# A change to a kernel

A Trainium2 kernel in raw Bass. Each change is traced through the code before it is run; then its result is given, and at the end why.

## The inputs

From the reference program:

~~~python
D_MODEL = 1024
BATCH = 1
SEQ = 256
DEPTH = 2
HEAD_DIM = 64
N_SB_HEADS = 12
SB_WIDTH = N_SB_HEADS * HEAD_DIM
N_MEM_HEADS = 4
MEM_WIDTH = N_MEM_HEADS * HEAD_DIM
MEM_TOKENS = 256
MIX_WIDTH = SB_WIDTH + MEM_WIDTH
POOL_WINDOWS = (2, 4, 8, 16)
N_POOL_GROUPS = len(POOL_WINDOWS)
POOL_WIDTH = SB_WIDTH
POOL_GROUP = POOL_WIDTH // N_POOL_GROUPS
D_FF = -(-8 * D_MODEL // (3 * 256)) * 256
SB_BLOCK = 128
N_A_LAYERS = DEPTH // 2
N_B_LAYERS = DEPTH - N_A_LAYERS
EPS = 1e-6
DEPTH_2 = 1
N_HEADS_A = 8
N_IDX_HEADS = 8
IDX_DIM = 32
TOPK_TOKENS = 256
N_HEADS_B = 8
N_KV_GROUPS_B = 2
HEADS_PER_GROUP = N_HEADS_B // N_KV_GROUPS_B
CMP_BLOCK = 32
CMP_STRIDE = 16
CMP_HIDDEN = 128
SLC_BLOCK = 64
N_SLC_BLOCKS = 16
WINDOW = 512
FORCED_SCORE = 1.0e4
N_BUCKETS = 32
MAX_DISTANCE = 128
D_FF_2 = 4 * D_MODEL
Q_BLOCK_A = 128
Q_BLOCK_B = 64
W_QA = N_HEADS_A * HEAD_DIM
W_KA = HEAD_DIM
W_VA = HEAD_DIM
W_QI = N_IDX_HEADS * IDX_DIM
W_KI = IDX_DIM
W_WI = N_IDX_HEADS
def setup_inputs(seed=0):
    out = dict(first_inputs(seed))
    for name, value in second_inputs(seed + 1).items():
        if name != "x":
            out[name + "_2"] = value
    return out
def setup_inputs(seed=0):
    import zlib
    import numpy as np
    out = dict(_drawn_inputs(seed))
    spreads = {}
    factors = {'mem_norm': 8.0,
     'kv_norm': 2.841,
     'b_norm_mix': 4.897,
     'norm_mix_2': 3.283,
     'cmp_pe_k_2': 8.0,
     'cmp_pe_v_2': 3.078,
     'norm_mlp_2': 3.141,
     'norm_final_2': 2.727}
    for name, (base, spread) in spreads.items():
        noise = np.random.default_rng([zlib.crc32(name.encode()), seed]).standard_normal(out[name].shape)
        drawn = base * np.exp(spread * noise) if base else spread * noise
        out[name] = __import__('jax').numpy.asarray(drawn.astype(out[name].dtype))
    for name, factor in factors.items():
        out[name] = (out[name] * factor).astype(out[name].dtype)
    return out
~~~

## The kernel

This version passes the check below. Parts that the changes do not touch are left out, as marked.

~~~python
import math
from contextlib import ExitStack
import numpy as np
import concourse.bass as bass
from concourse import mybir
S = 256
D = 1024
P = 128
KC = D // P
FF1 = 2816
FF2 = 4096
SB = 768
# ... lines 13 to 26 left out
JOBS = [("in", 4, 2, "dve"), ("mem_a", 2, 1, "act"), ("mem_b", 2, 1, "act"), ("a_out", 4, 2, "dve"),
        ("a_gu", 22, 11, "dve"), ("a_down", 11, 2, "dve"), ("kv", 6, 3, "act"), ("q", 4, 2, "dve"),
        ("b_out", 4, 2, "dve"), ("b_gu", 22, 11, "dve"), ("b_down", 11, 2, "dve"), ("front", 6, 3, "act"),
        ("cmp_k", 1, 0, ""), ("front_rest", 1, 1, "act"), ("cmp_v", 1, 0, ""), ("front_a", 2, 1, "act"),
        ("gates", 8, 4, "act"), ("branch_b", 2, 2, "dve"),
        ("branch_a", 2, 2, "dve"), ("out2", 4, 2, "dve"), ("up2", 16, 8, "dve"), ("down2", 16, 2, "dve")]
U0, G0, EMPTIED_BY, PAIR = {}, {}, [], []
# ... lines 34 to 49 left out
def emptied(g, engine):
    return EMPTIED_BY[:g + 1].count(engine)
# ... lines 52 to 61 left out
def build(nc, A):
    fp32, f32r, i32 = mybir.dt.float32, mybir.dt.float32r, mybir.dt.int32
    ACT, ALU, AX = mybir.ActivationFunctionType, mybir.AluOpType, mybir.AxisListType
    ctx = ExitStack()
    with ctx:
# ... lines 67 to 146 left out
        ps = ctx.enter_context(nc.psum_tensor("ps", [P, 8, 512], fp32))
# ... lines 148 to 152 left out
        s_gact, s_gdve = sem("groups_emptied_act"), sem("groups_emptied_dve")
# ... lines 154 to 166 left out
        s_qk, s_qkc = sem("qk_transposed"), sem("qk_copied")
        s_lg, s_m, s_e, s_p = sem("logits"), sem("row_max"), sem("exps"), sem("probs")
# ... lines 169 to 178 left out
        s_clr = sem("cmp_logits_read")
        s_uarg, s_tanh = sem("gelu_arg"), sem("gelu_tanh")
        s_clg, s_clm, s_cex, s_cp, s_cpt, s_cptc = (sem(n) for n in ("cmp_logits", "cmp_shifted", "cmp_exps",
            "cmp_probs", "cmp_probsT", "cmp_probsT_copied"))
        s_gb, s_ix, s_rl, s_ac = (sem(n) for n in ("head_gates", "index_products", "index_relu",
# ... lines 184 to 207 left out
        def bank(b, lo=0, hi=512):
            return ps[:, b, lo:hi]
        def both(t, cols, lo, n=512):
# ... lines 211 to 234 left out
        cmx, csum, crec = (tiny[:, 32 + 16 * n:48 + 16 * n] for n in range(3))
        gb = tiny[:, 80:128]
# ... lines 237 to 254 left out
        pc_v = pc[:, :].rearrange("p (h n) -> p h n", h=16)[:, :, 0:15]
# ... lines 256 to 278 left out
        def _(sp):
# ... lines 280 to 327 left out
            for j in range(2):
                load(U0["front_a"] + j, 0, A["front"][j * P:(j + 1) * P, :])
# ... lines 330 to 341 left out
        def _(pool):
# ... lines 343 to 396 left out
            pool.wait_ge(s_gact, emptied(G0["front"] + 1, "act"))
            copied(X_KC, C_KC + HD, -HD, HD)
            copied(X_VC, C_VC + HD, -HD, HD)
            pool.wait_ge(s_gact, emptied(G0["front"] + 2, "act"))
# ... lines 401 to 403 left out
            pool.wait_ge(s_gact, emptied(G0["front_rest"], "act"))
            copied(X_KW, C_KW + HD, -HD, HD)
            pool.wait_ge(s_sel, 1)
            for h in range(8):
                if h == 6:
                    pool.wait_ge(s_m, A0["nsa"] + 16)
                for T, (lo, hi) in enumerate(CAUSAL):
                    b0 = 384 * h + TABLE_J0 + 128 * T
                    ins = nc.gpsimd.tensor_tensor(sel_strip(h, lo, hi), strip[:, b0:b0 - (hi - lo):-1], sel[:, lo:hi],
                                                  ALU.add)
# ... lines 414 to 418 left out
        def _(act):
# ... lines 420 to 422 left out
            def link(ins):
                chain[0] += 1
                ins.then_inc(s_act, 1)
                act.wait_ge(s_act, chain[0])
# ... lines 427 to 452 left out
            def enter_norm(norm, prev, set_, dsts, following, rows_first=False, squares_first=False):
# ... lines 454 to 459 left out
                act.wait_ge(s_gdve, emptied(G0[prev], "dve"))
# ... lines 461 to 464 left out
                act.wait_ge(s_gdve, emptied(G0[prev] + 1, "dve"))
# ... lines 466 to 492 left out
            def empty_group(g, view, norm, func=ACT.Copy, hi=512):
# ... lines 494 to 496 left out
                ins.then_inc(s_gact, 1)
# ... lines 498 to 539 left out
            def q_copy(k, dst, b, scale):
                act.wait_ge(s_qk, k)
                A_(dst, bank(b), ACT.Copy, scale=scale).then_inc(s_qkc, 1)
# ... lines 543 to 569 left out
            def corrections(job, counted, bs, b_of):
                if not isinstance(b_of, int) or b_of >= 2:
                    act.wait_ge(s_gdve, emptied(G0[job] - 1, "dve") + b_of - 1)
# ... lines 573 to 631 left out
            def sb_softplus(p):
                if p == 0:
                    for e in range(2):
                        act.wait_ge(s_abs, e + 1)
                        v = sb_half(sbE, 0, e)
                        link(A_(v, v, ACT.Exp))
# ... lines 638 to 718 left out
            split_hi(U0["front_a"])
# ... lines 720 to 725 left out
            split_hi(U0["front_a"] + 1)
            act.wait_ge(s_gact, emptied(G0["front_rest"], "act"))
            A_(gb.rearrange("p (t n) -> p t n", t=2), both(front, W_FRONT, C_GB, 24), ACT.Exp, scale=-1.0)\
# ... lines 729 to 743 left out
            front_block("front_a", 0, U0["front_a"] + 2, 0)
            q_copy(11, ch(TT, 14, 2), 7, 1.0)
            act.wait_ge(s_clm, 1)
            A_(pc_v, pc_v, ACT.Exp).then_inc(s_cex, 1)
# ... lines 748 to 751 left out
            n, a0 = len(CAUSAL_PAIRS), A0["nsa"]
            for p in range(n + 3):
                if p >= 4 and p % 2 == 0:
                    for end in ends_of(p - 4):
                        pair_hi(end, s_pv, a0 + 2 * p - 4)
                if 2 <= p < n + 2:
                    act.wait_ge(s_pv, a0 + 2 * p - 6)
                    for e in range(2):
                        act.wait_ge(s_pt, a0 + 2 * p - 3 + e)
# ... lines 761 to 763 left out
                if p < n:
                    for e in range(2):
                        a = a0 + 2 * p + e
# ... lines 767 to 782 left out
            act.wait_ge(s_gact, emptied(G0["gates"] + 3, "act"))
# ... lines 784 to 831 left out
        def _(dve):
            V = nc.vector
            chain = [0]
            def link(ins):
                chain[0] += 1
                ins.then_inc(s_dve, 1)
                dve.wait_ge(s_dve, chain[0])
# ... lines 839 to 848 left out
            def inverse_rms(name, tile=None):
# ... lines 850 to 852 left out
                link(V.scalar_tensor_tensor(v, ssq[:, 0:2][:, at], EPS, ssq[:, 2:4][:, at], ALU.add, ALU.add))
                link(V.tensor_scalar(y.bitcast(i32), v.bitcast(i32), -0.5, float(0x5F3759DF), ALU.mult, ALU.add))
                link(V.scalar_tensor_tensor(g, v, -0.5, y, ALU.mult, ALU.mult))
                for step in range(3):
                    link(V.tensor_tensor(e, g, y, ALU.mult))
                    ins = V.scalar_tensor_tensor(y, e, 1.5, y, ALU.add, ALU.mult)
                    if step < 2:
                        ins.then_inc(s_dve, 1)
                        chain[0] += 1
                        link(V.scalar_tensor_tensor(g, e, 1.5, g, ALU.add, ALU.mult))
# ... lines 863 to 881 left out
            def add_to_x(name, units, nb):
                half_done(name, nb, units)
                if name in ("a_down", "b_down"):
                    for T in range(2):
                        v = tok(x_sb, D, T)[:, 512 * nb:512 * nb + 512]
                        ins = V.scalar_tensor_tensor(v, bank(2 * PAIR[G0[name] + nb] + T), rst[name[0] + "_ffn"][:, T:T + 1], v,
                                                     ALU.mult, ALU.add)
# ... lines 889 to 891 left out
                V.tensor_tensor(v, v, pair_banks(PAIR[G0[name] + nb]), ALU.add).then_inc(s_gdve, 1)
# ... lines 893 to 921 left out
            def mem_max(stage, h):
                dve.wait_ge(s_lg, A0[stage] + h + 1)
                V.tensor_reduce(m_max[h], bank(MEM_L[h // 2] + h % 2).rearrange("p (t n) -> p t n", t=2),
                                AX.X, ALU.max, negate=True).then_inc(s_m, 1)
            def mem_norm(stage, h):
                dve.wait_ge(s_e, A0[stage] + h + 1)
                link(V.reciprocal(m_rec[h], m_sum[h]))
# ... lines 929 to 939 left out
            link(V.memset(cw[:, 60:80], 0.0))
            dve.wait_ge(s_idn, 2)
            V.tensor_tensor(stack, ident[0:60, 0:30], ident[0:60, 30:60], ALU.add).then_inc(s_stk, 1)
# ... lines 943 to 985 left out
            dve.wait_ge(s_gdve, emptied(G0["in"] + 1, "dve"))
            dve.wait_ge(s_blank, N_BLANK)
            def window_sum(dst, src, c0, w):
                link(V.tensor_tensor(dst[:, c0:, w - 1:], src[:, c0:, w - 1:], src[:, c0:, w // 2 - 1:S + PAD - w // 2],
                                     ALU.add))
# ... lines 991 to 1042 left out
            def gated_dve(name, done, norm):
                def body(bs, i, entry=False):
# ... lines 1045 to 1054 left out
                    V.tensor_tensor(slices(t), quad_banks(bs % 2, 0, S), slices(c_), ALU.add).then_inc(s_gdve, 1)
                    dve.wait_ge(s_gdve, emptied(G0[name] - 1, "dve") + b_of + 1)
# ... lines 1057 to 1109 left out
            def sb_plus(p, heads=(0, 1)):
                for e in heads:
# ... lines 1112 to 1114 left out
                    V.scalar_tensor_tensor(sb_half(sbL, p, e), bank(SB_BANK[p % 3] + e, 0, 384), 0.0,
                                           sb_half(sbE, p, e), ALU.max, ALU.add).then_inc(s_sbl, 1)
# ... lines 1117 to 1164 left out
            link(inverse_rms("mix2"))
# ... lines 1166 to 1169 left out
            def x2_assemble(n):
                dve.wait_ge(s_x2t, n + 1)
                for par in range(2):
                    for g in range(2):
# ... lines 1174 to 1180 left out
                        ins = V.tensor_tensor(dst, src, pe_, ALU.add)
# ... lines 1182 to 1186 left out
            x2_assemble(0)
            x2_assemble(1)
            x2_lo(0)
            split_lo(U0["front_rest"], n=8 * 192)
            x2_lo(1)
            split_lo(U0["cmp_v"])
            dve.wait_ge(s_gact, emptied(G0["front"] + 2, "act"))
            V.tensor_scalar(wi.rearrange("p (t n) -> p t n", t=2), both(front, W_FRONT, C_WI, 8), (8 * 32) ** -0.5, None,
                            ALU.mult).then_inc(s_wi, 1)
            split_lo(U0["front_a"])
            def index_sum(h):
                dve.wait_ge(s_rl, h + 1)
                dve.wait_ge(*((s_ac, h) if h else (s_wi, 1)))
                for T, (lo, hi) in enumerate(CAUSAL):
                    r = pt[:, 512 * (h % 2) + lo:512 * (h % 2) + hi]
                    s_ = sc[:, lo:hi]
                    w = wi[:, 8 * T + h:8 * T + h + 1]
                    if h == 0:
                        ins = V.tensor_scalar(s_, r, w, None, ALU.mult)
                    else:
                        ins = V.scalar_tensor_tensor(s_, r, w, s_, ALU.mult, ALU.add)
                ins.then_inc(s_ac, 1)
            index_sum(0)
            index_sum(1)
            index_sum(2)
            index_sum(3)
            split_lo(U0["front_a"] + 1)
            dve.wait_ge(s_gbe, 1)
            link(V.tensor_scalar(gb, gb, -NEG, 1.0, ALU.min, ALU.add))
            V.reciprocal(gb, gb).then_inc(s_gb, 1)
            dve.wait_ge(s_hid, 1)
            link(V.tensor_copy(ga1, bank(7, 0, 60)))
            link(V.tensor_tensor(ga2, ga1, ga1, ALU.mult))
            link(V.tensor_scalar(ga2, ga2, 0.044715, 1.0, ALU.mult, ALU.add))
            link(V.tensor_tensor(ga2, ga2, ga1, ALU.mult))
            V.tensor_scalar(ga2, ga2, float(np.sqrt(2.0 / np.pi)), -40.0, ALU.mult, ALU.max).then_inc(s_uarg, 1)
            index_sum(4)
            index_sum(5)
            dve.wait_ge(s_tanh, 1)
            link(V.tensor_scalar(gth, gth, 1.0, None, ALU.add))
            link(V.reciprocal(gth, gth))
            V.tensor_tensor(gel, gth, ga1, ALU.mult).then_inc(s_gel, 1)
            index_sum(6)
            index_sum(7)
            n, a0 = len(CAUSAL_PAIRS), A0["nsa"]
            replaced = 0
            def top_found():
                if replaced:
                    dve.wait_ge(s_dve, replaced)
                for T, (lo, hi) in enumerate(CAUSAL):
                    ins = V.max(top8[:, 8 * T:8 * T + 8], sc[:, lo:hi])
                return marked(ins)
            def top_taken(found):
                dve.wait_ge(s_dve, found)
                for T, (lo, hi) in enumerate(CAUSAL):
                    ins = V.match_replace(sc[:, lo:hi], top8[:, 8 * T:8 * T + 8], sc[:, lo:hi], TAKEN)
                return marked(ins)
            dve.wait_ge(s_strip, 32)
            dve.wait_ge(s_ac, 8)
            for T, (lo, hi) in enumerate(CAUSAL):
                ins = V.tensor_tensor(sc[:, lo:hi], sc[:, lo:hi], caus[:, 256 * T:256 * T + hi - lo], ALU.add)
            ins.then_inc(s_cau, 1)
            split_lo(U0["gates"])
            split_lo(U0["gates"] + 1)
            dve.wait_ge(s_clg, 1)
            for T in range(2):
                for odd in range(2):
                    v = pc[:, 256 * T:256 * T + 256].rearrange("p (h z n) -> p h z n", h=4, z=2)[:, :, odd, 0:15]
                    at = (8 + odd) * 384 + 224 + 128 * T
                    b_ = strip[:, at:at + 1]
                    b_ = bass.AP(b_.tensor, b_.offset, [b_.ap[0], [768, 4], [-16, 15]])
                    src = bank(5 + odd, 60 * T, 60 * T + 60).rearrange("p (h n) -> p h n", h=4)
                    ins = V.tensor_tensor(v, src, b_, ALU.add)
            ins.then_inc(s_clr, 1)
            dve.wait_ge(s_clr, 1)
            def per_row(t):
                return bass.AP(t.tensor, t.offset, [t.ap[0], [1, 16], [0, 15]])
            link(V.tensor_reduce(cmx, pc_v, AX.X, ALU.max))
            link(V.tensor_scalar(cmx, cmx, -1.0e20, None, ALU.max))
            V.tensor_tensor(pc_v, pc_v, per_row(cmx), ALU.subtract).then_inc(s_clm, 1)
# ... lines 1267 to 1281 stand in the diff
                    for end in ends:
                        pair_lo(end, his=ends[-1][0] + 1)
                if p < n:
                    u = CAUSAL_PAIRS[p]
                    for e in range(2):
                        a = a0 + 2 * p + e
                        if p >= 2:
# ... lines 1289 to 1303 stand in the diff
                        replaced = top_taken(found)
                if p == 1:
                    split_lo(U0["gates"] + 2)
                if p in GATE_SPLIT_LO:
                    split_lo(U0["gates"] + GATE_SPLIT_LO[p])
                if p < n:
                    inverted = []
                    for e in range(2):
                        dve.wait_ge(s_e, a0 + 2 * p + e + 1)
                        inverted.append(marked(V.reciprocal(rrec[e], rsum[e])))
                    for e in range(2):
                        dve.wait_ge(s_dve, inverted[e])
                        for T, (lo, hi) in enumerate(CAUSAL):
                            v, r = prob_of(p, e, lo, hi), rrec[e][:, T:T + 1]
                            if u["gate"] is None:
                                ins = V.tensor_scalar(v, v, r, None, ALU.mult)
                            else:
                                g = 24 * T + u["gate"] + e
                                ins = V.tensor_scalar(v, v, r, gb[:, g:g + 1], ALU.mult, ALU.mult)
                        ins.then_inc(s_p, 1)
                if p in TOP_STEPS:
                    replaced = top_taken(found)
                if p == max(TOP_STEPS):
                    dve.wait_ge(s_dve, replaced)
                    V.tensor_scalar(sel[:, 0:384], sc[:, 0:384], TAKEN, NEG, ALU.not_equal, ALU.mult).then_inc(s_sel, 1)
            gv = gates[:, :].rearrange("p (t n) -> p t n", t=2)
            split_lo(U0["branch_a"])
            split_lo(U0["branch_a"] + 1)
            dve.wait_ge(s_mm, U0["branch_b"] + 2)
            dve.wait_ge(s_sig, 1)
            for nb in range(2):
                v = gv[:, :, D + 512 * nb:D + 512 * nb + 512]
                V.tensor_tensor(v, v, pair_banks(PAIR[G0["branch_b"] + nb]), ALU.mult).then_inc(s_gdve, 1)
            split_lo(U0["out2"])
            dve.wait_ge(s_sig, 2)
            for nb in range(2):
                half_done("branch_a", nb, 2)
                va = gv[:, :, 512 * nb:512 * nb + 512]
                vb = gv[:, :, D + 512 * nb:D + 512 * nb + 512]
                V.tensor_tensor(va, va, pair_banks(PAIR[G0["branch_a"] + nb]), ALU.mult).then_inc(s_gdve, 1)
                dve.wait_ge(s_gdve, emptied(G0["branch_a"] + nb, "dve"))
                V.tensor_tensor(va, va, vb, ALU.add).then_inc(s_mx, 1)
                if nb:
                    split_lo(U0["out2"] + 1)
                transposed_lo(SET["branches"], [(None, a_hi, a_lo)], (2 * nb, 2 * nb + 1))
            rest("out2", 4)
            enter_norm("mlp2", "out2", 4, "mlp2", [(GCOL["norm_mlp_2"], a_hi, a_lo)], "up2")
            dve.wait_ge(s_rst, NORM["mlp2"] + 1)
            link(V.tensor_tensor(rms2, rst["mlp2"], rst["mlp2"], ALU.mult))
            def up2(bs, i, qs=(0, 1)):
                b_of = bs + 2 * i
                for q in qs:
                    split_lo(U0["up2"] + 2 * bs + 2 + q, i)
                dve.wait_ge(s_cor, 22 + b_of + 1)
                if not isinstance(b_of, int) or b_of >= 2:
                    dve.wait_ge(s_hhi, 22 + b_of - 1)
                t = slot(mlp_a, bs % 2)
                V.tensor_tensor(slices(t), quad_banks(bs % 2, 0, S), slices(slot(mlp_b, bs % 2)), ALU.add).then_inc(s_gdve, 1)
                dve.wait_ge(s_gdve, emptied(G0["up2"] - 1, "dve") + b_of + 1)
                V.scalar_tensor_tensor(t, t, 0.0, t, ALU.max, ALU.mult).then_inc(s_gh, 1)
                dve.wait_ge(s_hhi, 22 + b_of + 1)
                cols = bass.ds(1024 * bs + 2048 * i, 1024)
                V.tensor_tensor(h_lo[:, cols], t, h_hi[:, cols].bitcast(fp32), ALU.subtract).then_inc(s_hlo, 1)
            up2(0, 0, (1, 2))
            up2(1, 0, (1,))
            with dve.Fori(0, 2) as i:
                up2(2, i)
                up2(3, i)
            up2(6, 0)
            up2(7, 0)
            rest("down2", 16)
            dve.wait_ge(s_gfin, 32)
            def last_add(T, n):
                dve.wait_ge(s_last, 2 * T + n + 1)
                lo, hi = LAST_COLUMNS[T][n]
                src = bank(4, 0, 256)
                if n < 2:
                    hi, src = lo + 512, bank(2 * PAIR[G0["down2"] + n] + T)
                else:
                    dve.wait_ge(s_xadd, 2 * T + n)
                v = tok(x_sb, D, T)[:, lo:hi]
                V.scalar_tensor_tensor(v, src, rms2[:, T:T + 1], v, ALU.mult, ALU.add).then_inc(s_xadd, 1)
# ... lines 1386 to 1390 left out
            def last_mean(T):
                n = len(LAST_COLUMNS[T]) - 1
                dve.wait_ge(s_ssq, NORM["final2"] + 2 * T + n)
                if T:
                    V.scalar_tensor_tensor(var[:, 1:2], last_sum(1, 0), EPS, last_sum(1, 1), ALU.add, ALU.add)\
                        .then_inc(s_mean, 1)
                else:
                    V.tensor_scalar(var[:, 0:1], last_sum(0, 0), EPS, None, ALU.add).then_inc(s_mean, 1)
            def last_rows(T):
# ... lines 1400 to 1403 left out
                link(V.tensor_scalar(e, last_sum(T, n), var[:, T:T + 1], -0.5, ALU.add, ALU.mult))
                dve.wait_ge(s_root, T + 1)
                link(V.reciprocal(g, g))
                link(V.scalar_tensor_tensor(e, e, g, g, ALU.mult, ALU.mult))
                V.scalar_tensor_tensor(y, e, 1.5, g, ALU.add, ALU.mult).then_inc(s_rst, 1)
# ... lines 1409 to 1422 left out
        def _(pe):
# ... lines 1424 to 1427 left out
            def pair_free(g, q):
                before = [h for h in range(g) if q in PAIRS[h]]
                if before:
                    e = EMPTIED_BY[before[-1]]
                    pe.wait_ge(s_gact if e == "act" else s_gdve, emptied(before[-1], e))
# ... lines 1433 to 1532 left out
            def normed(set_):
                seen = set()
                def need(c):
                    if c // 2 not in seen:
                        seen.add(c // 2)
# ... lines 1538 to 1547 left out
            def x_flips(prev, nb):
                def call():
                    pe.wait_ge(s_gdve, emptied(G0[prev] + nb, "dve"))
# ... lines 1551 to 1651 left out
            def mem_logits(stage, p, qT, mkT):
                for T in range(2):
                    for e in range(2):
# ... lines 1655 to 1657 left out
                        if T:
                            ins.then_inc(s_lg, 1)
# ... lines 1660 to 1686 left out
            pe.wait_ge(s_gact, emptied(G0["mem_a"], "act"))
            two_chunks(5, mem_keys(0))
            memory_piece(1)
            pe.wait_ge(s_qkc, 1)
# ... lines 1691 to 1764 left out
            def blocks_loop(name, bs, i):
# ... lines 1766 to 1768 left out
                else:
                    pe.wait_ge(s_gdve, emptied(G0[name] - 1, "dve") + b_of - 1)
# ... lines 1771 to 1793 left out
            def b_round(r):
                pe.wait_ge(s_gact, emptied(G0["kv"] + 1, "act"))
# ... lines 1796 to 1808 left out
            def query_rows():
                pe.wait_ge(s_qkc, 2)
# ... lines 1811 to 1885 left out
            pe.wait_ge(s_qkc, 5)
            pe.wait_ge(s_neg, 1)
            pe.wait_ge(s_idr, 1)
            pe.wait_ge(s_gdve, emptied(G0["q"], "dve"))
# ... lines 1890 to 1903 left out
            for p in range(5):
                sb_sums(p)
                if p == 1:
                    pe.wait_ge(s_gdve, emptied(G0["q"] + 1, "dve"))
# ... lines 1908 to 1945 left out
            def cmp_flips():
                pe.wait_ge(s_gact, emptied(G0["front"] + 1, "act"))
# ... lines 1948 to 1974 left out
            def index_products(four):
                if four:
                    pe.wait_ge(s_rl, 4)
                    pe.wait_ge(s_gact, emptied(G0["front_rest"], "act"))
                else:
                    pe.wait_ge(s_gact, emptied(G0["front"] + 2, "act"))
# ... lines 1981 to 1994 left out
            def index_inputs():
                pe.wait_ge(s_gact, emptied(G0["front"] + 2, "act"))
# ... lines 1997 to 2005 left out
                    MM(ps[32 * q:32 * q + 32, 7, 0:30], w2[:, 32 * (q % 2):32 * (q % 2) + 32], gel[:, 0:30],
                       start=True, stop=True)
                for g in range(2):
                    for q in range(4):
                        ins = MM(ps[32 * q:32 * q + 32, 7, P + HD * g:P + HD * g + HD], cw[:, 30 + 15 * g:62 + 15 * g],
                                 w2[:, HD:2 * HD], start=True, stop=True)
                ins.then_inc(s_cmpp, 1)
            def q_head(slot0, h, T):
                return TT[64 * (h % 2):64 * (h % 2) + 64, S * (slot0 + h // 2) + P * T:S * (slot0 + h // 2) + P * T + P]
            def cmp_logits():
                pe.wait_ge(s_cmpc, 1)
                pe.wait_ge(s_qkc, 9)
                for T in range(2):
                    for h in range(8):
                        c0 = 60 * T + 15 * (h // 2)
                        r = slice(64 * (h % 2), 64 * (h % 2) + 64)
                        ins = MM(bank(5 + h % 2, c0, c0 + 15), q_head(4, h, T),
                                 kcmpT[r, 15 * (h // 4):15 * (h // 4) + 15], start=True, stop=True)
                ins.then_inc(s_clg, 1)
            def cmp_transposes():
                pe.wait_ge(s_cp, 1)
                pe.wait_ge(s_qkc, 12)
                for hh in range(2):
                    for T in range(2):
                        ins = nc.tensor.transpose(bank(6, S * hh + P * T, S * hh + P * T + P),
                                                  pc[:, S * T + P * hh:S * T + P * hh + P], ident[:, :])
                ins.then_inc(s_cpt, 1)
            def front_a_piece(n):
                us, g = U0["front_a"] + n // 4, G0["front_a"]
                if n == 0:
                    group_free(g)
                if n % 4 == 0:
                    pe.wait_ge(s_lo, us + 1)
                ins = mult_pieces(us, [(n, 2 * PAIR[g], 512, 512 * (n % 4))], AH, 0, KC - 1)
                if n % 4 == 3:
                    ins.then_inc(s_mm, 1)
            def gate_piece(n):
                u, k = n // 4, n % 4
                us, g = U0["gates"] + u, G0["gates"] + u // 2
                if n % 8 == 0:
                    group_free(g)
                if k == 0:
                    pe.wait_ge(s_lo, us + 1)
                ins = mult_pieces(us, [(4 * (u % 2) + k, 2 * PAIR[g], 512, 512 * k)], AH, 0, KC - 1)
                if k == 3:
                    ins.then_inc(s_mm, 1)
            for b in range(3):
                group_free(G0["front"] + b)
                for q in range(2):
                    block_unit(U0["front"] + 2 * b + q, 0, q, G0["front"] + b, AH,
                               before={(0, 0): {2: x_flips("b_down", 1)}, (2, 0): {2: cmp_flips, 3: cmp_flips_exchanged}}.get((b, q)),
                               need=normed("mix2") if b == 0 else None)
            cmp_products(0)
            group_free(G0["front_rest"])
            block_unit(U0["front_rest"], 0, 0, G0["front_rest"], AH, wd=192, nk=8, before={4: index_inputs})
            pe.wait_ge(s_x2p, 2)
            pe.wait_ge(s_qkc, 7)
            index_products(0)
            cmp_products(1)
            pe.wait_ge(s_rl, 1)
            front_a_piece(0)
            front_a_piece(1)
            cmp_hidden()
            index_products(1)
            front_a_piece(2)
            pe.wait_ge(s_rl, 5)
            queries(6, C_QB)
            front_a_piece(3)
            front_a_piece(4)
            pe.wait_ge(s_rl, 6)
            queries(5, C_QB + 256)
            cmp_kv()
            front_a_piece(5)
            pe.wait_ge(s_rl, 8)
            keys(4, C_KS, X_KS, 5)
            front_a_piece(6)
            cmp_logits()
            front_a_piece(7)
            keys(7, C_KW, X_KW, 6)
            pe.wait_ge(s_idr, 1)
# ... lines 2086 to 2092 stand in the diff
                    return MM(logits_of(p, e, T), q_head(u["q"], u["head"] + e, T),
                              TT[64 * e:64 * e + 64, k0:k0 + P * (T + 1)], start=True, stop=True)
                if p % 2 == 0:
                    product(0, 1).then_inc(s_lb, 1)
                    product(1, 0)
                    product(1, 1).then_inc(s_lg, 1)
                    product(0, 0).then_inc(s_lg, 1)
                else:
                    product(0, 0)
                    product(1, 0)
                    product(0, 1).then_inc(s_lg, 1)
                    pe.wait_ge(s_lb, p // 2 + 1)
                    product(1, 1).then_inc(s_lg, 1)
            def pair_transposes(p):
                pe.wait_ge(s_ptc, a0 + 2 * p - 4)
                for e in range(2):
                    pe.wait_ge(s_p, a0 + 2 * p + e + 1)
                    for c in range(3):
                        ins = nc.tensor.transpose(bank(TB + e, P * c, P * c + P), prob_of(p, e, P * c, P * c + P),
                                                  ident[:, :])
                    ins.then_inc(s_pt, 1)
            def pair_values(p):
                u = CAUSAL_PAIRS[p]
                o, v = u["out"], [tok(front, W_FRONT, T)[:, u["v"]:u["v"] + HD] for T in range(2)]
                pe.wait_ge(s_ptc, a0 + 2 * p - 2)
                if p % 2 == 0:
                    pe.wait_ge(s_olo, o)
                outs = [out_of(o)[64 * e:64 * e + 64] for e in range(2)]
                if u["cmp"]:
                    for e in range(2):
                        h = u["head"] + e
                        q0 = 32 * (h % 4)
                        MM(outs[e], vcmp[q0:q0 + 15, HD * (h // 4):HD * (h // 4) + HD],
                           pct[q0:q0 + 15, S * (h // 4):S * (h // 4) + S], start=True, stop=False)
                for e in range(2):
                    MM(outs[e], v[0], probT_of(p, e)[:, 0:S], start=u["first"] and not u["cmp"], stop=False)
                for e in range(2):
# ... lines 2130 to 2143 stand in the diff
            queries(7, C_QA + 256)
            gate_piece(5)
            cmp_transposes()
            gate_piece(6)
            gate_piece(7)
            pair_logits(2)
            pair_logits(3)
            pe.wait_ge(s_cptc, 1)
            pe.wait_ge(s_qkc, 13)
            for p in range(0, n, 2):
                pair_transposes(p)
                gate_piece(8 + 2 * p)
                pair_transposes(p + 1)
                for k in range(3):
                    gate_piece(9 + 2 * p + k)
                pair_values(p)
                pair_values(p + 1)
                if p + 4 < n:
                    pair_logits(p + 4)
                    pair_logits(p + 5)
            pe.wait_ge(s_olo, O0["dsa"])
            pe.wait_ge(s_m, a0 + 2 * n)
            wide_job("branch_b", 2, MH, c0=4)
            pe.wait_ge(s_olo, O0["dsa"] + 4)
            def mix_flips(nb):
                def call():
                    pe.wait_ge(s_mx, nb + 1)
                    flips(lambda T: tok(gates, 2 * D, T), (2 * nb, 2 * nb + 1))
                return call
            def a_columns(j, nb, ks=(0, 1)):
                return mult_pieces(U0["branch_a"] + j, [(2 * j + k, 2 * PAIR[G0["branch_a"] + nb], 512, D * k + 512 * nb)
                                                        for k in ks], MH, 0, 3)
            group_free(G0["branch_a"])
            pe.wait_ge(s_lo, U0["branch_a"] + 1)
            a_columns(0, 0)
            pe.wait_ge(s_lo, U0["branch_a"] + 2)
            a_columns(1, 0).then_inc(s_half, 1)
            group_free(G0["branch_a"] + 1)
            a_columns(0, 1).then_inc(s_mm, 1)
            a_columns(1, 1, (0,))
            mix_flips(0)()
            a_columns(1, 1, (1,)).then_inc(s_mm, 1)
            wide_job("out2", 4, AH, before={0: {3: mix_flips(1)}}, need=normed("branches"), inside=x_flips("out2", 0))
            first_block("up2", "mlp2", "out2")
            blocks_loop("up2", 1, 0)
            with pe.Fori(0, 3) as i:
                blocks_loop("up2", 2, i)
                blocks_loop("up2", 3, i)
            wide_job("down2", 16, HH, need=lambda c: pe.wait_ge(s_hlo, 22 + c // 4 + 1), by_tile=True)
def distance_buckets():
    n = np.arange(512 - TABLE_J0)
    large = 16 + (np.log(np.maximum(n, 1).astype(np.float32) / np.float32(16)) / np.float32(math.log(128 / 16)) * np.float32(16)).astype(np.int32)
    of = np.where(n < 16, n, np.minimum(large, 31))
    return [(int(np.flatnonzero(of == k)[0]), int(np.flatnonzero(of == k)[-1]) + 1) for k in range(32)]
BUCKETS = distance_buckets()
FIRST_PARTS = (0, 1024, 512, 1536)
B_ROUNDS = [("k", 0), ("k", 2), ("k", 4), ("m", 0)]
SB_BANK = (6, 0, 4)
MEM_L = (6, 4)
MEM_OUT = {0: 6, 1: 4, 8: 6, 9: 4}
CAUSAL = ((0, 128), (128, 384))
LAST_ROWS = (((0, 640), (640, 1024)), ((0, 384), (384, 704), (704, 1024)))
LAST_COLUMNS = (((0, 512), (512, 1024)), ((0, 512), (512, 768), (768, 1024)))
GROUP_PARTS = ((slice(0, P), 0, 0), (slice(0, 64), 1, 2 * P), (slice(64, P), 1, 3 * P + 64), (slice(0, P), 2, 5 * P + 64))
GROUP_BLOCKS = (((0, 0), (1, 2 * P)), ((0, P), (1, 3 * P), (2, 5 * P)), ((1, 4 * P), (2, 6 * P)))
def units_of(o0, chunk0, heads):
    out = []
    for h, branches in enumerate(heads):
        for n, b in enumerate(branches):
            end = h % 2 == 1 and n == len(branches) - 1
            out.append({"bias": None, "sel": False, "gate": None, "cmp": False, "head": h, "first": n == 0,
                        "last": n == len(branches) - 1, "pair": (o0 + h // 2, h % 2 == 0 and n == 0),
                        "end": (o0 + h // 2, chunk0 + h // 2) if end else None, **b})
    return out
CAUSAL_PAIRS = []
for _h in range(0, 8, 2):
    _out = O0["nsa"] + _h // 2
    CAUSAL_PAIRS += [
        {"head": _h, "bias": 8 + _h, "gate": 8 + _h, "sel": False, "cmp": True, "q": 4,
         "k": (12 + _h // 4, 13 - _h // 4),
# ... lines 2224 to 2310 left out
~~~

## The check

Each version is built for the chip and then run in the instruction-level simulator with its race detector on. The run must end, and the outputs must be finite and agree with the reference within bounds. A version can fail by a data race, a semaphore race, a deadlock, NaN or inf, wrong values, a read of memory that it has not written, or a refusal by the build. The simulator fills memory that was never written with NaN and refuses most reads of bytes that still belong to an earlier tile.

## Change 1, to the kernel above

~~~diff
--- before.py
+++ after.py
@@ -1267,15 +1267,14 @@
             dve.wait_ge(s_cau, 1)
             for _k in range(TOPS_AHEAD):
                 replaced = top_taken(top_found())
-            def cmp_norm():
-                dve.wait_ge(s_cex, 1)
-                link(V.tensor_reduce(csum, pc_v, AX.X, ALU.add))
-                link(V.tensor_scalar(csum, csum, 1.0e-30, None, ALU.max))
-                link(V.reciprocal(crec, csum))
-                dve.wait_ge(s_gb, 1)
-                link(V.tensor_tensor(crec.rearrange("p (t n) -> p t n", t=2), crec.rearrange("p (t n) -> p t n", t=2),
-                                     gb.rearrange("p (t n) -> p t n", t=2)[:, :, 0:8], ALU.mult))
-                V.tensor_tensor(pc_v, pc_v, per_row(crec), ALU.mult).then_inc(s_cp, 1)
+            dve.wait_ge(s_cex, 1)
+            link(V.tensor_reduce(csum, pc_v, AX.X, ALU.add))
+            link(V.tensor_scalar(csum, csum, 1.0e-30, None, ALU.max))
+            link(V.reciprocal(crec, csum))
+            dve.wait_ge(s_gb, 1)
+            link(V.tensor_tensor(crec.rearrange("p (t n) -> p t n", t=2), crec.rearrange("p (t n) -> p t n", t=2),
+                                 gb.rearrange("p (t n) -> p t n", t=2)[:, :, 0:8], ALU.mult))
+            V.tensor_tensor(pc_v, pc_v, per_row(crec), ALU.mult).then_inc(s_cp, 1)
             for p in range(n + 3):
                 if p >= 4 and p % 2 == 0:
                     ends = ends_of(p - 4)
@@ -1289,15 +1288,13 @@
                             dve.wait_ge(s_pt, a - 3)
                         if u["sel"]:
                             dve.wait_ge(s_selb, u["bias"] + e + 1)
-                        dve.wait_ge(s_lg, a0 + 2 * (p if p < 2 else p | 1) + 2)
+                        dve.wait_ge(s_lg, a0 + 2 * (p | 1) + 2)
                         for T, (lo, hi) in enumerate(CAUSAL):
                             b0 = 384 * (u["bias"] + e) + TABLE_J0 + 128 * T
                             b_ = sel_strip(u["bias"] + e, lo, hi) if u["sel"] else strip[:, b0:b0 - (hi - lo):-1]
                             ins = V.tensor_tensor_reduce(prob_of(p, e, lo, hi), logits_of(p, e, T), b_, -1.0, -NEG,
                                                          ALU.add, ALU.min, nmax[e][:, T:T + 1])
                         ins.then_inc(s_m, 1)
-                if p == 0:
-                    cmp_norm()
                 for k in range(TOP_STEPS.get(p, 0)):
                     found = top_found()
                     if k + 1 < TOP_STEPS[p]:
@@ -2086,7 +2083,7 @@
             n, a0 = len(CAUSAL_PAIRS), A0["nsa"]
             def pair_logits(p):
                 u = CAUSAL_PAIRS[p]
-                if p < 2 or p % 2 == 0:
+                if p % 2 == 0:
                     pe.wait_ge(s_m, a0 + 2 * p)
                 def product(e, T):
                     k0 = S * u["k"][e]
@@ -2130,14 +2127,13 @@
                     MM(outs[e][:, P:S], v[1], probT_of(p, e)[:, S:S + P], start=False, stop=u["last"])\
                         .then_inc(s_pv, 1)
             gate_piece(0)
-            pe.wait_ge(s_clr, 1)
-            pe.wait_ge(s_qkc, 10)
-            pe.wait_ge(s_gact, emptied(G0["front_a"], "act"))
-            pair_logits(0)
             gate_piece(1)
             gate_piece(2)
+            pe.wait_ge(s_gact, emptied(G0["front_a"], "act"))
             queries(6, C_QA)
+            pe.wait_ge(s_clr, 1)
             pe.wait_ge(s_qkc, 11)
+            pair_logits(0)
             pair_logits(1)
             gate_piece(3)
             gate_piece(4)
~~~

### Trace

1. The diff, hunk by hunk.
   - DVE, before the pair loop: the body of `cmp_norm` is now inline, after the `TOPS_AHEAD` rounds. It touches `csum`, `crec`, `gb`, `pc_v`, `s_cex`, `s_gb`, `s_cp`.
   - DVE, in the loop: the `s_lg` target becomes `a0 + 2 * (p | 1) + 2`. It changes only for p = 0, from a0+2 to a0+4. The call `cmp_norm()` at p = 0 is gone.
   - PE, `pair_logits`: the `s_m` wait now applies only to even p. For p = 1 the wait for a0+2 is gone.
   - PE, issue order: `pair_logits(0)` moves after `gate_piece(1)`, `gate_piece(2)` and `queries(6, C_QA)`. The waits on `s_clr` and `s_qkc` move with it, and `s_qkc` 10 merges into 11. The `s_gact` wait on `front_a` stays before `queries(6, C_QA)`.

2. Inline normalisation: can `s_cex` arrive? ACT issues `front_block("front_a", ...)`, `q_copy(11, ch(TT, 14, 2), 7, 1.0)`, `act.wait_ge(s_clm, 1)`, then the `Exp` with `then_inc(s_cex, 1)`. DVE has already issued the subtract with `then_inc(s_clm, 1)`. The front_a group comes from `front_a_piece(7)`. `s_qk` 11 should come from `keys(7, C_KW, X_KW, 6)`. Both stand on PE before `gate_piece(0)`. None of these needs the DVE pair loop.

3. Are the data of the inline block ordered? `s_cex` covers the exponentials, and each intermediate write of `csum`, `crec` passes through `link`, which waits for `s_dve`. `gb` is covered by `dve.wait_ge(s_gb, 1)`. The last multiply increments `s_cp`, which `cmp_transposes` waits on before reading `pc`. The operands are the same as in the function, so their legality does not change. This part closes.

4. Does the new p = 0 wait deadlock? DVE now needs `s_lg` ≥ a0+4.
   - `pair_logits(0)` gives two increments: `product(1, 1)` and `product(0, 0)`.
   - `pair_logits(1)` gives two more: `product(0, 1)` and `product(1, 1)`.
   - With p = 1 odd, PE no longer waits on `s_m`. Its inner wait is `s_lb` ≥ 1, given by `product(0, 1).then_inc(s_lb, 1)` in pair 0.
   - Pair 0 waits `s_m` ≥ a0, which is from the earlier stages.
   
   PE therefore reaches a0+4 without a row maximum of pair 0, and the suspected cycle closes.

5. Middle and last trips. At p = 2, PE waits `s_m` ≥ a0+4, which DVE reaches after p = 0 and 1. DVE at p = 2 and 3 waits a0+8, given by pairs 2 and 3, which PE issues together. The last even/odd pair has the same form, and these values are unchanged by the diff. For p = 0 the larger wait also keeps the DVE reads of pair 0 behind PE's writes of pair 1, so dropping the p = 1 `s_m` wait creates no DVE read beside a PE write.

6. Is the `s_qkc` count enough? `cmp_logits` waits 9. After `queries(5, ...)` come `keys(4, ...)` and `keys(7, ...)`, giving 10 and 11; the printed `q_copy(11, ..., 7, 1.0)` reads bank 7 and agrees. `queries(6, C_QA)` is then 12 and `queries(7, C_QA + 256)` is 13, which matches the waits 12 and 13 in `cmp_transposes` and before the transposes loop. Waiting 11 before pair 0 is stronger than 10. It does not wait for copy 12, so ACT being held at `s_clm` does not matter for it.

7. What does `s_clr` protect? `cmp_logits` writes `bank(5 + h % 2, c0, c0 + 15)`, so columns 0 to 119 of banks 5 and 6. DVE reads them by `src = bank(5 + odd, 60 * T, 60 * T + 60)`. The read at T = 1, odd = 1 is bank 6, columns 60 to 119, and it is the one with `ins.then_inc(s_clr, 1)`.

8. Which PE instructions now stand between `cmp_logits` and `pe.wait_ge(s_clr, 1)`? They are `front_a_piece(7)`, `keys(7, ...)`, the three gate pieces and `queries(6, C_QA)`. The last names bank 6. The body of `queries` is left out. `q_copy(k, dst, b, scale)` copies all of `bank(b)` into a two-chunk destination, and `cmp_transposes` waits copy 12 before writing bank 6. So `queries(6, C_QA)` fills bank 6, including the columns of the compressed logits. In the earlier order `pe.wait_ge(s_clr, 1)` stood before it; now it stands after it.

9. Could another wait order the DVE read before that write?
   - `gate_piece(0)` waits `s_lo` ≥ `U0["gates"] + 1`. DVE meets that with `split_lo(U0["gates"])`, which precedes `split_lo(U0["gates"] + 1)`, the wait on `s_clg` and the four reads. `gate_piece(1)` and `(2)` have u = 0 and k ≠ 0, so they add no wait. Only `gate_piece(4)` needs the next unit.
   - `group_free` for the first gate group waits for earlier groups on its bank pair. No DVE emptying lies between the compressed logits and their read; the front groups are waited on through `s_gact`.
   - `pe.wait_ge(s_gact, emptied(G0["front_a"], "act"))` is met by ACT's `front_block`, which stands before `act.wait_ge(s_clm, 1)`. It therefore does not carry DVE's later progress through any printed line.
   - PE's previous waits on `s_rl`, `s_idr` and `s_qkc` all predate the read.

10. Could timing alone cover it? After `cmp_logits`, DVE has a split of a second unit still to do after the one PE waits for. The detector looks for ordering, and none is printed. PE may write bank 6 while DVE reads it, on all partitions. The Trainium skill's PSUM page says that a TensorE write and a VectorE access to one bank and quadrant at once is a `PSUM_COLLISION`, whatever the columns. If PE wins outright, DVE reads transposed queries as logits.

11. Remaining places. `queries(7, C_QA + 256)` still follows the wait for `s_qkc` 11, so bank 7 has been copied. `pair_logits(0)` keeps `s_clr` and the `front_a` wait ahead of it. `cmp_transposes` on bank 6 waits `s_cp` and copy 12. These close. Whether `queries` contains a wait of its own is not printed; its other calls have their waits outside, as in `pe.wait_ge(s_rl, 5)` before `queries(6, C_QB)`.

12. Weighing. The DVE change and the `s_lg`/`s_m` protocol are consistent and do not deadlock. The fault met first is the write of bank 6 by `queries(6, C_QA)` with no order against DVE's read of the compressed logits there, because the `s_clr` wait now follows it. The forecast is a data race on PSUM bank 6, with the unseen body of `queries` and the omitted ACT lines as the remaining doubt.

Verdict before the run: it fails with a data race (chance of passing: 27 in 100).

### Result

The version failed with a data race.

~~~text
PsumBankConflict: PSUM bank conflict (core 0): PE WRITE(ps) and the earlier DVE READ(ps) both use PSUM bank 6, partitions 0-31, and nothing orders them: the earlier instruction is DVE instruction #516 and engine PE is only synchronized with DVE instructions through #511.
Prior Instruction I-2776 : DVE TensorTensor out=[dt.float32@pc_69_set+288:[[512, 128], [64, 4], [1, 15]]] in=[dt.float32@ps_set+3132:[[4096, 128], [1, 60]], dt.float32@strip_102_set+3808:[[6144, 128], [768, 4], [-16, 15]]] op=AluOpType.add  update:S[cmp_logits_read]++1
Current Instruction I-6524 :  PE Matmult wait:S[groups_emptied_act]>=10 out=[dt.float32@ps_set+3072:[[4096, 128], [1, 128]]] in=[dt.float32@ident_55_set:[[128, 128], [1, 128]], dt.float32@front_103_set:[[4480, 128], [1, 128]]] start_tensor_calc=True stop_tensor_calc=True is_transpose=True tile_size=(128, 128) tile_position=(0, 0) 
~~~

## Trying a fix

Step 8 found this. The DVE read at `ps_set+3132` is bank 6, column 60, the last read counted by `s_clr`; the PE transpose of `front` into `ps_set+3072` is `queries(6, C_QA)`. `s_clr` counts that read, so its wait is put back ahead of the call.

~~~diff
--- before.py
+++ after.py
@@ -2131,6 +2131,6 @@
             gate_piece(2)
             pe.wait_ge(s_gact, emptied(G0["front_a"], "act"))
+            pe.wait_ge(s_clr, 1)
             queries(6, C_QA)
-            pe.wait_ge(s_clr, 1)
             pe.wait_ge(s_qkc, 11)
             pair_logits(0)
~~~

PE now writes bank 6 only after DVE's four reads. They need `s_clg` from `cmp_logits` and the split of the second gate unit, which the passing version also awaited before `gate_piece(1)`, so no cycle appears. `pair_logits(0)` still follows every wait. The remaining risk is a second fault hidden behind the first, in the inline normalisation or in the dropped `s_m` wait; steps 3 to 5 hold for both. Chance of passing: 88 in 100.

The patched version passed the check.

The pass confirms that the `s_clr` wait was the missing order, and that the inline normalisation and the dropped `s_m` wait hide no second fault the check can see; the patched version was not run on a chip. The patch cures the fault and keeps the rest of the change. It gives up only the overlap of `queries(6, C_QA)` with DVE's reads of the compressed logits. That the call writes bank 6 at the reported place rests on its left-out body.

## Why change 1 failed

The rule comes from the checker's message and also from the PSUM page of the Trainium skill: a TensorE write and a VectorE read of one PSUM bank and quadrant must be ordered. Before change 1, `pe.wait_ge(s_clr, 1)` stood ahead of `pair_logits(0)` and so ahead of the transposes of `queries(6, C_QA)`.

On a chip. The harm was not run: an overlap is a `PSUM_COLLISION` with wrong read data, and a write that lands first replaces the logits.

The trace in hindsight. The forecast was right. Steps 7 to 9 decided it: the read of bank 6, the write by `queries(6, C_QA)`, and no wait between them.

Step 10 claims more than the printed code shows in "After `cmp_logits`, DVE has a split of a second unit still to do". `split_lo(U0["gates"] + 1)` stands before `dve.wait_ge(s_clg, 1)`, and the body of `split_lo` with its waits is left out, so the split may or may not be done by then. The printed waits order PE only after `split_lo(U0["gates"])`.

Step 8 inferred the write of bank 6 from the call and from `q_copy`. The message bears this out with a transpose from `front` into columns 0 to 127. It also answers step 11's doubt about a hidden wait: none ahead of this write orders it after the read.

To carry over. When a PE block that refills a PSUM bank is moved across a wait, check that some wait still orders the block's first write to the bank after the last VectorE or ScalarE read of its old contents. A wait on a third engine's counter does this only if that engine was itself ordered after the read before the increment that is counted.
